# A change to a kernel

A Trainium2 kernel in raw Bass. Each change is traced through the code before it is run; then its result is given, and at the end why.

## The inputs

From the reference program:

~~~python
D_MODEL = 2048
BATCH = 1
SEQ = 512
DEPTH = 1
GRID_W = 64
CTX_LEN = 256
MLA_HEADS = 8
MLA_NOPE = 128
MLA_ROPE = 64
MLA_QK_DIM = MLA_NOPE + MLA_ROPE
MLA_V = 128
MLA_Q_RANK = 512
MLA_KV_RANK = 256
NA_HEADS = 8
NA_HEAD_DIM = 128
NA_KH = 8
NA_KW = 16
MLA_OUT = MLA_HEADS * MLA_V
NA_WIDTH = NA_HEADS * NA_HEAD_DIM
MIX_WIDTH = MLA_OUT + NA_WIDTH
IN_MLA = MLA_Q_RANK + MLA_KV_RANK + MLA_ROPE
IN_WIDTH = IN_MLA + 3 * NA_WIDTH
N_EXPERTS = 16
EC_CAPACITY_FACTOR = 2
D_EXPERT = 1024
ROPE_THETA = 10000.0
EPS = 1e-6
Q_BLOCK = 128
N_MOD = 6
MLA_SCALE = MLA_QK_DIM ** -0.5
NA_SCALE = NA_HEAD_DIM ** -0.5
kernel_name = "hybrid_mla_natten_ec_moe_dit"
_drawn_inputs = setup_inputs
def setup_inputs(seed: int = 0) -> dict:
    key = jax.random.key(seed)
    ks = jax.random.split(key, 32)
    f32 = jnp.float32
    D = D_MODEL
    def nrm(k, shape, scale):
        return jax.random.normal(k, shape, f32) * scale
    def gain(k, shape):
        return 1.0 + 0.02 * jax.random.normal(k, shape, f32)
    return {
        "x": nrm(ks[0], (BATCH, SEQ, D), 1.0),
        "c": nrm(ks[1], (BATCH, D), 1.0),
        "ctx": nrm(ks[2], (BATCH, CTX_LEN, D), 1.0),
        "c_ctx": nrm(ks[3], (D,), 1.0),
        "w_mod": nrm(ks[4], (DEPTH, D, N_MOD * D), 0.5 * D ** -0.5),
        "b_mod": nrm(ks[5], (DEPTH, N_MOD * D), 0.01),
        "g_norm1": gain(ks[6], (DEPTH, D)),
        "w_in": nrm(ks[7], (DEPTH, D, IN_WIDTH), D ** -0.5),
        "g_qa": gain(ks[8], (DEPTH, MLA_Q_RANK)),
        "w_qb": nrm(ks[9], (DEPTH, MLA_Q_RANK, MLA_HEADS * MLA_QK_DIM), MLA_Q_RANK ** -0.5),
        "g_kva": gain(ks[10], (DEPTH, MLA_KV_RANK)),
        "w_kvb": nrm(ks[11], (DEPTH, MLA_KV_RANK, MLA_HEADS * (MLA_NOPE + MLA_V)), MLA_KV_RANK ** -0.5),
        "g_q_mla": gain(ks[12], (DEPTH, MLA_QK_DIM)),
        "g_k_mla": gain(ks[13], (DEPTH, MLA_QK_DIM)),
        "g_q_na": gain(ks[14], (DEPTH, NA_HEAD_DIM)),
        "g_k_na": gain(ks[15], (DEPTH, NA_HEAD_DIM)),
        "rpb_na": nrm(ks[16], (DEPTH, NA_HEADS, 2 * NA_KH - 1, 2 * NA_KW - 1), 0.1),
        "g_out_mla": gain(ks[17], (DEPTH, MLA_OUT)),
        "g_out_na": gain(ks[18], (DEPTH, NA_WIDTH)),
        "w_out": nrm(ks[19], (DEPTH, MIX_WIDTH, D), MIX_WIDTH ** -0.5),
        "g_norm2": gain(ks[20], (DEPTH, D)),
        "w_router": nrm(ks[21], (DEPTH, D, N_EXPERTS), D ** -0.5),
        "w_gate": nrm(ks[22], (DEPTH, N_EXPERTS, D, D_EXPERT), D ** -0.5),
        "w_up": nrm(ks[23], (DEPTH, N_EXPERTS, D, D_EXPERT), D ** -0.5),
        "w_down": nrm(ks[24], (DEPTH, N_EXPERTS, D_EXPERT, D), D_EXPERT ** -0.5),
    }
def setup_inputs(seed=0):
    import zlib
    import numpy as np
    out = dict(_drawn_inputs(seed))
    spreads = {}
    factors = {'b_mod': 3.359,
     'g_norm1': 8.0,
     'g_qa': 8.0,
     'g_kva': 8.0,
     'g_q_mla': 8.0,
     'g_k_mla': 8.0,
     'g_q_na': 8.0,
     'g_k_na': 8.0,
     'rpb_na': 8.0,
     'g_out_mla': 8.0,
     'g_out_na': 8.0,
     'g_norm2': 8.0}
    for name, (base, spread) in spreads.items():
        noise = np.random.default_rng([zlib.crc32(name.encode()), seed]).standard_normal(out[name].shape)
        drawn = base * np.exp(spread * noise) if base else spread * noise
        out[name] = __import__('jax').numpy.asarray(drawn.astype(out[name].dtype))
    for name, factor in factors.items():
        out[name] = (out[name] * factor).astype(out[name].dtype)
    return out
~~~

## The kernel

This version passes the check below. Parts that the changes do not touch are left out, as marked.

~~~python
from contextlib import ExitStack
import numpy as np
import concourse.bass as bass
from concourse import mybir
F32 = mybir.dt.float32
F32R = mybir.dt.float32r
U32 = mybir.dt.uint32
ALU = mybir.AluOpType
ACT = mybir.ActivationFunctionType
AX = mybir.AxisListType
P = 128
D = 2048
KD = D // P
SEQ = 512
CTX = 256
TOK = SEQ + CTX
LT = SEQ // P
AT = TOK // P
GRID_W = 64
ROWS = SEQ // GRID_W
HEADS = 8
NOPE = 128
ROPE = 64
# ... lines 24 to 32 left out
N_EXP = 16
# ... lines 34 to 38 left out
NB = 512
MODB = D // NB
NEG = -3.0e38
KF = F_EXP // P
PAIRS = N_EXP // 2
PRE = 10
PIECES = KD + KF
KV_N = IN_MLA - Q_RANK
KEYS_2 = TOK // 2
QKV_N = Q_RANK // P * QK + KV_RANK // P * (NOPE + VD)
SLOT_AT = [12, 4, 5, 0, 2, 6, 7, 1, 3, 8]
ACC_SLOTS = (7, 8)
FIRST_SLOTS = list(range(PRE))
SECOND_SLOTS = [a for a in FIRST_SLOTS if a != ACC_SLOTS[0]]
RING_SLOTS = [a for a in FIRST_SLOTS if a not in ACC_SLOTS]
ARENA_KB = 208
SLOT_OF_PIECE = FIRST_SLOTS + SECOND_SLOTS
while len(SLOT_OF_PIECE) < PAIRS * PIECES:
    SLOT_OF_PIECE += RING_SLOTS
SCRATCH = 2048
# ... lines 59 to 65 stand in the diff
WIN = P + 2 * HALO
NA_KEYS = SEQ + 2 * HALO
NA_CHUNKS = NA_KEYS // P + CTX // P
UNITS = 2 * LT
KQ = 4
N_BLOCKS = 6
W_KV = 4
W_NA = 8
# ... lines 74 to 93 left out
BLOCK_AT = [SLOTS.index((W_NA + 4 * b, 0)) for b in range(N_BLOCKS)]
# ... lines 95 to 115 left out
def mod_schedule():
    total = sum(slot_time(s) for s in range(MOD_FIRST, MOD_LAST))
    done, at, plan = 0, 0.0, {}
# ... lines 119 to 121 left out
        plan[s] = list(range(done, upto))
# ... lines 123 to 131 left out
MOD_GROUP = 4
# ... lines 133 to 143 left out
FIRST_A = {1: 0, 2: 2, 3: 4, 5: 7}
FIRST_B = {1: 1, 2: 3, 3: 5, 4: 6, 5: 8, 6: 9}
# ... lines 146 to 151 stand in the diff
    plan = []
    for h in range(HEADS):
        g = h + 1
        proj_a, proj_b, turns_at = (FIRST_A, FIRST_B, FIRST_TURNS) if h == 0 else (PROJ_A, PROJ_B, TURNS)
        for u in range(UNITS):
            n = UNITS * h + u
            turns = turns_at.get(u, ()) if g < HEADS else ()
# ... lines 159 to 170 left out
            if g == HEADS:
                plan.append(("early", u // EARLY, u % EARLY))
            if n >= 1:
                plan.append(("turn", (n - 1) // UNITS, (n - 1) % UNITS))
            plan.append(("exp", h, u))
            if g < HEADS and u < 2:
                plan.append((("wkv_hi", "wkv_lo")[u], g, 0))
# ... lines 178 to 185 stand in the diff
    plan += [("turn", h, last), ("out_turn", h, last - 1)] + rest[2:4]
    plan += [("pv", h, last), ("mix_low", h, last - 1)] + rest[4:]
    return plan + [("out_turn", h, last), ("mix_low", h, last)] + [(kind, 1, c) for c in range(SPLITS) for kind in ("split_hi", "split_lo")]
PLAN = attention_plan()
def first_prep(s):
    at = s - BLOCK_AT[5]
    if at < 0:
        return []
    steps = []
    if at in (2, 3):
        steps.append((("ckv_hi", "ckv_lo")[at - 2], 0, 0))
    if at in (4, 5):
# ... lines 198 to 204 left out
def out_plan():
    plan, rows = [], 0
    for n in range(8 * LT):
        plan.append(("project", n // LT, n % LT))
        for lag, kind in ((1, "x1_turn"), (2, "route")):
# ... lines 210 to 218 left out
class Arena:
    def __init__(self, tensor):
        self.tensor = tensor
    def take(self, at, *dims):
        at = int(at)
# ... lines 224 to 230 left out
def build_layer(nc, t, out):
    ctx = ExitStack()
    with ctx:
# ... lines 234 to 237 left out
        def sem(name):
            return ctx.enter_context(nc.semaphore(name))
# ... lines 240 to 246 left out
        K = 256
        arena = Arena(sb("arena", [P, ARENA_KB * K]))
        arena_at = nc.sbuf_base - 4 * ARENA_KB * K
        def own(name, at, *dims, dt=F32R):
            return nc.alloc_sbuf_tensor_at(name, [P, *dims], dt, offset=arena_at + 4 * int(at))[:]
# ... lines 252 to 272 left out
        w_lo = [own(f"wl{i}", (144.5 + 8 * i) * K, KQ * NB) for i in range(3)]
        w_hi = [own(f"wh{i}", (168.5 + 8 * i) * K, KQ * NB) for i in range(2)]
        stage = [arena.take((184.5 + 2 * i) * K, NB) for i in range(3)]
        mix_hi = own("mix_hi", 0, KD, SEQ)
        mix_lo = own("mix_lo", 32 * K, KD, SEQ)
        wo_raw = [own(f"wor{i}", (64 + 32 * i) * K, KD // 2, NB, dt=F32) for i in range(2)]
        wo_lo = [own(f"wol{i}", (64 + 32 * i) * K, KD // 2, NB) for i in range(2)]
# ... lines 280 to 287 stand in the diff
        qkv_at = (110.5 * K, 193.5 * K)
# ... lines 289 to 291 left out
        wkv_lo = [own(f"wkvl{i}", a + Q_RANK // P * QK, KV_RANK // P, NOPE + VD) for i, a in enumerate(qkv_at)]
        wkv_hi = [own(f"wkvh{i}", a * K, KV_RANK // P, NOPE + VD) for i, a in enumerate((205.5, 159))]
        na_at = (135.5 * K, 162.5 * K)
# ... lines 295 to 300 stand in the diff
        biased = arena.take(180.5 * K, WIN + CTX)
        probsT_n = arena.take(182.5 * K, 4, P)
        probsT_m = arena.take(184.5 * K, AT, P)
        o_sb = arena.take(187.5 * K, 2, VD)
# ... lines 305 to 310 stand in the diff
        junk_d = arena.take(144 * K, NB)
        lgT = arena.take(146 * K, 2, P)
        x1 = arena.take(160 * K, LT, D)
# ... lines 314 to 316 left out
        moe_row = [arena.take(16 * s * K, 2 * D) for s in SLOT_AT]
# ... lines 318 to 329 left out
        def const(name, *dims):
            at, n = CONST_AT[name]
# ... lines 332 to 339 left out
        gk_nope, gq_nope, gqn, gkn, gout = (const(n) for n in ("gk_nope", "gq_nope", "gqn", "gkn", "gout"))
        bcol, bcol2 = const("bcol"), const("bcol2")
        slot_no, token_no = const("slot_no"), const("token_no", LT, 2)
        ones = sb("ones", [P, P])
        ccol = sb("ccol", [P, 2, KD])
# ... lines 345 to 350 stand in the diff
        shift2 = modcol2[:, 0:KD]
# ... lines 352 to 355 left out
        w_router = const("cos2", KD, N_EXP)
# ... lines 357 to 360 left out
        lbrow = sb("lbrow", [1, N_EXP])
        lbias = sb("lbias", [P, N_EXP])
        logits = sb("logits", [P, LT, N_EXP])
        probs_r = sb("probs_r", [P, LT, N_EXP])
        picked_t = logits
# ... lines 366 to 383 left out
        SM = ps("SM", [P, 1024])
        SN = ps("SN", [P, 512])
        TM = ps("TM", [P, 1024])
        TN = ps("TN", [P, 512])
        MJ = ps("MJ", [P, 512])
        TR = ps("TR", [P, 512])
# ... lines 390 to 394 left out
        SM2 = [SM[:, c * NB:c * NB + KEYS_2] for c in range(2)]
        SM_KEYS = SM[:].rearrange("p (a b) -> p a b", b=NB)[:, :, 0:KEYS_2]
        MODBANK, RSTD_BANK = (POOL6[4], POOL6[5]), POOL6[3]
# ... lines 398 to 421 left out
        na_in = [sem(f"na_in{i}") for i in range(2)]
        bias_in = [sem(f"bias_in{i}") for i in range(2)]
        mj_full, mj_taken, mj_squared, m_msd, m_rsd, m_nrmd, m_rope = (
# ... lines 425 to 431 stand in the diff
            sem(n) for n in ("pv_full", "o_set", "o_free", "ot_full", "mix_high", "mix_low"))
        wo_in = [sem(f"wo_in{i}") for i in range(2)]
        wo_high, wo_low = sem("wo_high"), sem("wo_low")
# ... lines 435 to 452 stand in the diff
            sem(n) for n in ("silu_done", "act_done", "at2_full", "at2_free", "y_done"))
# ... lines 454 to 464 left out
        def wait_spilled(eng, count):
            for i in range(3):
                eng.wait_ge(spilled[i], 16 * len(range(i, count, 3)))
# ... lines 468 to 474 left out
        def moe_slot(n):
            return SLOT_OF_PIECE[n]
# ... lines 477 to 484 stand in the diff
        @block.sync
        def _(sp):
            def load_w(w):
                if w >= 3:
                    wait_used(sp, w - 3)
                if w < W_KV:
                    src = t["w_qa"][w]
                elif w < W_NA:
                    src = t["w_kv"][w - W_KV]
                else:
                    src = t["w_na"][(w - W_NA) // 4, (w - W_NA) % 4]
                n = src.shape[1]
                sp.dma_start(w_raw[w % 3][:, 0:n], src).then_inc(wr_in[w % 3], 16)
            for kq in range(4):
                sp.dma_start(xT[:, 4 * kq:4 * kq + 4, :], t["tokens_t"][kq].rearrange("p (k n) -> p k n", n=TOK)).then_inc(tok_in[kq], 16)
# ... lines 500 to 524 left out
            def load_bias(g):
                sp.dma_start(bias_w[g % 2][:], t["bias"][g].rearrange("p (t n) -> p t n", n=WIN)).then_inc(bias_in[g % 2], 16)
            def load_na(g):
# ... lines 528 to 530 left out
                sp.dma_start(na_qT[a], qT_d[g]).then_inc(s, 16)
                sp.dma_start(na_kT[a][:, HALO:HALO + SEQ], kT_d[g, :, 0:SEQ]).then_inc(s, 16)
                sp.dma_start(na_kT[a][:, NA_KEYS:NA_KEYS + CTX], kT_d[g, :, SEQ:TOK]).then_inc(s, 16)
# ... lines 534 to 536 left out
                sp.dma_start(na_v[a][0:HALO, 1 + inner, :], v_d[SEQ - HALO:SEQ, cols]).then_inc(s, 16)
                sp.dma_start(na_v[a][:, NA_CHUNKS - 2:NA_CHUNKS, :], v_d[SEQ:TOK, cols].rearrange("(c p) d -> p c d", p=P)).then_inc(s, 16)
            def load_w_out(p):
                sp.dma_start(wo_raw[p % 2], t["w_out"][p // 2, p % 2].rearrange("p (k n) -> p k n", n=NB)).then_inc(wo_in[p % 2], 16)
# ... lines 541 to 556 left out
            sp.wait_ge(tq_full, V_ACC)
            wait_spilled(sp, V_ACC - Q_ACC + AT)
# ... lines 559 to 571 stand in the diff
            sp.wait_ge(m_nrmd, AT * HEADS)
            sp.wait_ge(pv_full, UNITS * (HEADS - 1))
            load_w_out(1)
            sp.wait_ge(modrow_out, 16)
            sp.dma_start(gate1_b[:], modrow_d[0:1, :].partition_broadcast(P)).then_inc(res_in, 16)
            sp.wait_ge(m_rope, LT * HEADS)
            sp.dma_start(w_router, t["w_router"].rearrange("p (k e) -> p k e", e=N_EXP)).then_inc(router_in, 16)
            sp.dma_start(tri, t["tri"]).then_inc(router_in, 16)
            sp.wait_ge(ot_full, UNITS * HEADS)
            sp.wait_ge(o_free, UNITS * HEADS)
            sp.dma_start(x1[:], t["tokens"].rearrange("(t p) n -> p t n", p=P)).then_inc(res_in, 16)
            def moe_load(n):
                sp.dma_start(moe_row[moe_slot(n)], moe_piece(n // PIECES, n % PIECES)).then_inc(moe_in[moe_slot(n)], 16)
            sp.wait_ge(tr_free, PREP * HEADS)
# ... lines 586 to 600 left out
            for n in range(5, PRE - 1):
                moe_load(n)
# ... lines 603 to 615 stand in the diff
                cols = slice(b * NB, (b + 1) * NB)
                for tile in range(LT):
                    sp.wait_ge(acc_done, 16 * (PAIRS - 1) + LT * b + tile + 1)
# ... lines 619 to 621 left out
        def _(pe):
# ... lines 623 to 673 left out
            for tile in range(AT):
                pe.wait_ge(diag_set, tile + 1)
                dst = RSTD_BANK[:, tile * P:(tile + 1) * P] if tile < LT else TR[:, (tile - LT) * P:(tile - LT + 1) * P]
# ... lines 677 to 693 left out
            def turn(n):
# ... lines 695 to 697 left out
                if n < LT:
                    src = [norm_q[n % 2][:, i * P:(i + 1) * P] for i in range(4)]
                elif n < Q_ACC:
                    src = [norm_kv[n % 2][:, i * P:(i + 1) * P] for i in range(2)]
                else:
                    src = [na_nrm[n % 2][:, i, :] for i in range(4)]
# ... lines 704 to 788 left out
            def scores(h, u):
                n, tile, a = UNITS * h + u, u // 2, h % 2
                cols = slice(tile * P, (tile + 1) * P)
                if u == 0:
                    pe.wait_ge(tr_free, PREP * (h + 1) - 1)
# ... lines 794 to 797 left out
                if u % 2 == 0:
                    if n >= 2:
                        pe.wait_ge(exp_done, n - 1)
# ... lines 801 to 807 stand in the diff
                            half = slice(c * ROPE, (c + 1) * ROPE)
                            mm = pe.matmul(SM2[c][:, keys], m_q2T[a][half, cols], m_k2T[a][half, keys], start=False, stop=(part == 1))
                else:
                    if u == 1:
# ... lines 812 to 820 stand in the diff
                pe.wait_ge(exp_done, n + 1)
# ... lines 822 to 825 left out
                src, dst, chunks = (probs_m, TM, AT) if u % 2 == 0 else (probs_n, TN, 4)
# ... lines 827 to 845 left out
            def project(p, tile, steps):
# ... lines 847 to 851 left out
                for i in steps:
                    k = (p % 2) * (KD // 2) + i
                    if tile == 0 and i % 2 == 0:
                        pe.wait_ge(wo_low, SPLITS * p + i // 2 + 1)
                    if p == 0 and i == HEADS - 1:
                        pe.wait_ge(mix_low, UNITS * i + 2 * tile + 1)
                    if p == 1 and i == HEADS - 1 and tile == 0:
                        pe.wait_ge(mix_low, UNITS * HEADS)
# ... lines 860 to 864 left out
            for kind, h, i in PLAN:
                if kind == "early":
                    if i == 0:
                        pe.wait_ge(mj_taken if h == 0 else tr_free, PREP * HEADS)
                    pe.wait_ge(mix_low, UNITS * i + 2 * h + 1)
# ... lines 870 to 882 left out
            def turn_x1(nb, tile):
# ... lines 884 to 889 left out
                for i in range(4):
                    k = 4 * nb + i
                    mm = pe.transpose(TR[:, i * P:(i + 1) * P], x1[:, tile, k * P:(k + 1) * P], ident[:])
                mm.then_inc(xt_full, 1)
            def route(nb, tile):
# ... lines 895 to 901 stand in the diff
                                   start=(r == 0), stop=(nb == MODB - 1), skip_group_check=True)
# ... lines 903 to 910 left out
            def keep_clock(n):
                for i in range(n):
                    pe.matmul(TM[:, NB:NB + P], ident[:], ones[:], start=True, stop=True)
            def shift_part():
                pe.wait_ge(router_in, 32)
                pe.wait_ge(route_set, 2)
# ... lines 917 to 926 stand in the diff
                if tile >= 2:
                    pe.wait_ge(at_free, tile - 1)
                pe.transpose(AFF[tile % 2][0:N_EXP, 0:P], probs_r[:, tile, 0:N_EXP], ident[:]).then_inc(at_full, 1)
            for kind, a, tile in OUT_PLAN:
# ... lines 931 to 952 left out
                elif kind == "soft" and tile >= 2:
# ... lines 954 to 956 left out
            turn_aff(LT - 2)
# ... lines 958 to 975 stand in the diff
                    pe.wait_ge(member_set, 1)
# ... lines 977 to 979 left out
                if k >= KD // 2:
                    if k == KD // 2:
                        pe.wait_ge(rows_set, 1)
                    at = (k - KD // 2) * P
                    pe.transpose((TR, MJ)[k % 2][:, 0:P], rows_0[:, at:at + P], ident[:]).then_inc(xt2_full, 1)
# ... lines 985 to 989 left out
            def gather(pair, q):
# ... lines 991 to 996 left out
                dst = (TR, MJ)[q % 2]
# ... lines 998 to 1030 left out
            def spread(pair, b, lo, hi):
# ... lines 1032 to 1035 left out
                for tile in range(lo, hi):
# ... lines 1037 to 1039 left out
                    rows, dst = memberT[:, tile * P:(tile + 1) * P], (SN, TN)[m % 2][:]
                    pe.matmul(dst, rows, y_hi[b % 2], start=True, stop=False)
                    pe.matmul(dst, rows, y_lo[b % 2], start=False, stop=True).then_inc(add_full, 1)
            GU = [SM[:, 0:512], SM[:, 512:1024], TM[:, 0:512], TM[:, 512:1024]]
            def gate_up(pair, k):
                n = PIECES * pair + k
                pe.wait_ge(moe_in[moe_slot(n)], moe_count(n))
                w = moe_w[moe_slot(n)]
                for b in range(4):
                    if pair and k == 0:
                        pe.wait_ge(y_done, 4 * pair - 3 + b)
                    for e in range(2):
# ... lines 1052 to 1059 stand in the diff
                    pe.wait_ge(acc_done, 16 * (PAIRS - 1))
                if j >= 2:
                    pe.wait_ge(gate2_set, j - 1)
# ... lines 1063 to 1074 stand in the diff
                    for i in range(4):
                        f = 4 * q + i
                        mm = pe.transpose(SN[:, i * P:(i + 1) * P] if q == 0 else TN[:, i * P:(i + 1) * P],
                                          act_on[pair][:, f * P:(f + 1) * P], ident[:])
# ... lines 1079 to 1086 stand in the diff
                for j in range(4):
                    f = 4 * (i % 2) + j
# ... lines 1089 to 1091 left out
                mm.then_inc(moe_used, 1)
# ... lines 1093 to 1129 left out
        def _(sc):
# ... lines 1131 to 1185 left out
            def turned(n):
# ... lines 1187 to 1196 left out
                else:
# ... lines 1198 to 1203 left out
                    gain, dst = (gqn, qT_d) if b < 2 else (gkn, kT_d)
# ... lines 1205 to 1342 left out
            for kind, a, tile in OUT_PLAN:
# ... lines 1344 to 1348 left out
                if (kind, a) == ("route", MODB - 1):
                    sc.wait_ge(x1_add, LT * (2 * MODB - 1) + tile + 1)
                    sc.dma_start(x1_block(MODB - 1, tile), x1[:, tile, D - NB:D]).then_inc(x1_out, 16)
# ... lines 1352 to 1361 left out
            for pair in range(PAIRS):
# ... lines 1363 to 1367 left out
                if pair == PAIRS - 1:
                    for j in range(MODB):
                        sc.wait_ge(sum_gated, 2 * LT * (j + 1))
# ... lines 1371 to 1377 stand in the diff
                    sc.activation(act_on[pair][:, b * NB:(b + 1) * NB], SM[:, b * NB:(b + 1) * NB], ACT.Silu).then_inc(silu_done, 1)
                for b in range(3):
                    high_rows(pair, b)
            high_rows(PAIRS - 1, 3)
        @block.gpsimd
        def _(po):
            po.memset(ones[:], 1.0).then_inc(filled, 1)
# ... lines 1385 to 1392 left out
            def rotate(dst, rows, tile, scratch, done, n0, twice=False):
                half = ROPE // 2
                po.tensor_tensor(scratch[:, 0, :], rows, cos2[:, tile, :], ALU.mult).then_inc(done, 1)
                po.tensor_tensor(scratch[:, 1, 0:half], rows[:, half:ROPE], sin2[:, tile, 0:half], ALU.mult).then_inc(done, 1)
                po.tensor_tensor(scratch[:, 1, half:ROPE], rows[:, 0:half], sin2[:, tile, half:ROPE], ALU.mult).then_inc(done, 1)
# ... lines 1398 to 1451 left out
            def pads(a):
                po.memset(na_kT[a][:, 0:HALO], 0.0).then_inc(pads_set, 1)
                po.memset(na_kT[a][:, HALO + SEQ:NA_KEYS], 0.0).then_inc(pads_set, 1)
# ... lines 1455 to 1457 left out
                po.memset(na_v[a][HALO:P, SEQ // P, :], 0.0).then_inc(pads_set, 1)
                po.wait_ge(pads_set, PADS * a + 4)
            po.wait_ge(const_in, 16)
            for s in range(S_FROM, S_TO):
# ... lines 1462 to 1470 left out
                    pads(0)
# ... lines 1472 to 1482 stand in the diff
            root(g_ms, g_rs, g_rsd, 2 * LT)
            for tile in range(LT):
                one = slice(tile, tile + 1)
                po.wait_ge(e_sumd, tile + 1)
                po.tensor_scalar(e_ms[:, one], e_sum[:, one], 1.0 / D, EPS, ALU.mult, ALU.add).then_inc(e_msd, 1)
# ... lines 1488 to 1499 left out
        def _(ve):
# ... lines 1501 to 1611 left out
            def take_sums(q):
# ... lines 1613 to 1615 left out
                ve.tensor_copy(modrow[:], MJ[:]).then_inc(mc_free, 1)
            def take_turned_sums(q):
                ve.wait_ge(mc_full, mod_sums_at(q) + 1)
                at = MOD_GROUP * (MOD_GROUP * q - MODB)
# ... lines 1620 to 1623 left out
            def low_latents():
                ve.wait_ge(kv_high, 1)
                ve.tensor_tensor(ckv_lo, ckvT, ckv_hi.bitcast(F32), ALU.subtract).then_inc(kv_low, 1)
            def low_wkv(g):
                ve.wait_ge(kv_high, g + 2)
                ve.tensor_tensor(wkv_lo[g % 2], wkv[g % 2], wkv_hi[g % 2].bitcast(F32), ALU.subtract).then_inc(kv_low, 1)
            def norm_prep(g, i):
                ve.wait_ge(m_rsd, PREP * g + i + 1)
                ve.wait_ge(mj_taken, PREP * g + i + 1)
# ... lines 1633 to 1635 left out
                ve.tensor_scalar(both, kpe_rot[:, i - LT, :].unsqueeze(1).broadcast_to([P, 2, ROPE]), one, None,
                                 ALU.mult).then_inc(m_nrmd, 1)
# ... lines 1638 to 1653 stand in the diff
                for table, gain in ((cos2, gq_b[:, NOPE:QK]), (sin2[:, :, 0:half], gq_b[:, NOPE + half:QK]),
                                    (sin2[:, :, half:ROPE], gq_b[:, NOPE:NOPE + half])):
# ... lines 1656 to 1767 left out
            def take_logits(tile):
# ... lines 1769 to 1771 left out
                ve.tensor_copy(lgT[:, tile % 2, :], MJ[:, tile * P:(tile + 1) * P]).then_inc(lg_take, 1)
# ... lines 1773 to 1790 left out
            def take_aff(tile):
                n = P // ROWS
                ve.wait_ge(at_full, tile + 1)
                dst = affT[0:N_EXP, :].rearrange("e (r c) -> e c r", c=GRID_W)[:, n * tile:n * tile + n, :]
                ve.tensor_copy(dst, AFF[tile % 2][0:N_EXP, 0:P].rearrange("e (c r) -> e c r", r=ROWS)).then_inc(at_free, 1)
# ... lines 1796 to 1804 left out
            for kind, a, tile in OUT_PLAN:
# ... lines 1806 to 1816 stand in the diff
                    if (a, tile) == (2 * MODB - 1, LT - 1):
                        last_squares()
# ... lines 1819 to 1825 stand in the diff
                    if tile < LT - 1:
# ... lines 1827 to 1837 left out
            for r in range(CAP // 8):
                eight = slice(8 * r, 8 * r + 8)
# ... lines 1840 to 1842 left out
                ve.wait_ge(top_step, 2 * r + 1)
# ... lines 1844 to 1857 stand in the diff
                    ve.wait_ge(mt_full, pair)
                ve.tensor_tensor(member.rearrange("p t (e s) -> p t e s", s=CAP),
                                 slot_no.unsqueeze(1).unsqueeze(1).broadcast_to([P, LT, 2, CAP]),
                                 slot_t[:, :, 2 * pair:2 * pair + 2].unsqueeze(3).broadcast_to([P, LT, 2, CAP]),
                                 ALU.is_equal).then_inc(member_set, 1)
            def members_ahead():
                ve.wait_ge(e_rsd, 2 * LT)
                ve.tensor_copy(token_no[:, :, 1], e_rs).then_inc(idx_set, 1)
                ve.tensor_tensor(member_1.rearrange("p t (e s) -> p t e s", s=CAP),
                                 slot_no.unsqueeze(1).unsqueeze(1).broadcast_to([P, LT, 2, CAP]),
                                 slot_t[:, :, 2:4].unsqueeze(3).broadcast_to([P, LT, 2, CAP]),
                                 ALU.is_equal).then_inc(member_set, 1)
            def take_index(pair):
                ve.wait_ge(idx_full, pair + 1)
                ve.tensor_copy(rows_rs[pair], SN[:, 1:2])
                ve.tensor_copy(rows_idx[pair], SN[:, 0:1]).then_inc(idx_set, 1)
# ... lines 1874 to 1877 left out
            def take_xsT(pair, q):
                ve.wait_ge(xt2_full, KD + 4 * (pair - 1) + q + 1)
                src = (TR, MJ)[q % 2]
# ... lines 1881 to 1884 left out
            def take_rows(pair):
                ve.wait_ge(ix_full, pair + 1)
                for e in range(2):
                    rows = slice(64 * e, 64 * e + CAP)
                    ve.tensor_copy(g_now[rows, pair % 2:pair % 2 + 1], TR[rows, 2 * pair + e:2 * pair + e + 1]).then_inc(pay_set, 1)
            def scaled_rows(pair, b):
                ve.wait_ge(moe_used, PIECES * pair + KD + 2 * b + 2)
                src = (SM, TM)[b // 2][:, (b % 2) * NB:(b % 2 + 1) * NB]
# ... lines 1893 to 1900 left out
            def accumulate(pair, b, lo, hi):
                cols = slice(b * NB, (b + 1) * NB)
                for tile in range(lo, hi):
                    m = 16 * pair + LT * b + tile
                    src, dst = (SN, TN)[m % 2][:], acc[tile][:, cols]
                    ve.wait_ge(add_full, m + 1)
                    if pair == 0:
                        ve.tensor_copy(dst, src).then_inc(acc_done, 1)
                    else:
                        ve.wait_ge(acc_done, m - 15)
                        ve.tensor_tensor(dst, dst, src, ALU.add).then_inc(acc_done, 1)
            def gate_sum(j):
# ... lines 1913 to 1917 left out
                for tile in range(LT):
                    dst, done = acc[tile][:, cols], 2 * (LT * j + tile)
                    ve.wait_ge(acc_done, 16 * (PAIRS - 2) + LT * j + tile + 1)
                    ve.tensor_tensor(dst, dst, (SN, TN)[j % 2][:], ALU.mult).then_inc(sum_gated, 1)
                    ve.wait_ge(sum_gated, done + 1)
                    ve.scalar_tensor_tensor(dst, x1[:, tile, cols], e_inv[:, tile:tile + 1], dst, ALU.mult, ALU.add).then_inc(sum_gated, 1)
# ... lines 1924 to 1935 left out
            for pair in range(PAIRS):
# ... lines 1937 to 1942 left out
                if more:
# ... lines 1944 to 1949 stand in the diff
                    ve.wait_ge(at2_full, 2 * pair + q + 1)
                    ve.tensor_copy(actT[:, 4 * q:4 * q + 4, :], (SN, TN)[q][:].rearrange("p (a b) -> p a b", b=P)).then_inc(at2_free, 1)
# ... lines 1952 to 1984 left out
CONST_AT = {}
# ... lines 1986 to 2070 left out
~~~

## The check

Each version is built for the chip and then run in the instruction-level simulator with its race detector on. The run must end, and the outputs must be finite and agree with the reference within bounds. A version can fail by a data race, a semaphore race, a deadlock, NaN or inf, wrong values, a read of memory that it has not written, or a refusal by the build. The simulator fills memory that was never written with NaN and refuses most reads of bytes that still belong to an earlier tile.

## Change 1, to the kernel above

~~~diff
--- before.py
+++ after.py
@@ -59,7 +59,6 @@
 HALF = D // 2
 assert ROWS == NA_KH and P % ROWS == 0
 MOD_RING = 6
-BY_HALVES = 4
 MOD_K = KD // (2 * MODB)
 W_AHEAD = {0: 1, 2: 2, 4: 3}
 HALO = NA_KW // 2 * ROWS
@@ -146,6 +145,8 @@
 FIRST_TURNS = {2: (0, 1), 3: (2, 3), 4: (4, 5), 5: (6,), 6: (7, 8), 7: (9,)}
 PREP = LT + AT
 SPLITS = 4
+NA_SPLIT = {3: 0, 4: 1, 5: 2}
+NA_PASSES = range(1, HEADS - 2)
 PADS = 4
 EARLY = HEADS - 1
 def attention_plan():
@@ -178,8 +179,11 @@
             plan += [("prep_turn", g, i) for i in turns[1:]]
             if n >= 2:
                 plan.append(("out_turn", (n - 2) // UNITS, (n - 2) % UNITS))
-            if h == 2 and u <= SPLITS:
-                plan += [("split_lo", 0, u - 1)] * (u > 0) + [("split_hi", 0, u)] * (u < SPLITS)
+            if g in NA_PASSES and u in NA_SPLIT:
+                plan.append(("na_split", g, NA_SPLIT[u]))
+            at = n - UNITS * 6 - SPLITS
+            if 0 <= at <= SPLITS:
+                plan += [("split_lo", 0, at - 1)] * (at > 0) + [("split_hi", 0, at)] * (at < SPLITS)
     h, last = HEADS - 1, UNITS - 1
     rest = [("early", n // EARLY, n % EARLY) for n in range(UNITS, 2 * EARLY)]
     plan += [("mix_low", h, last - 2), ("pv", h, last - 1)] + rest[0:2]
@@ -280,8 +284,10 @@
         wo_hi = [own(f"woh{i}", (80 + 32 * i) * K, KD // 2, NB) for i in range(2)]
         m_at = (96 * K, 144.5 * K)
         m_qT = [arena.take(a, SEQ) for a in m_at]
+        q_hi = [own(f"q_hi{i}", a, SEQ) for i, a in enumerate(m_at)]
         m_q2T = [arena.take(a + 2 * K, SEQ) for a in m_at]
         m_kT = [arena.take(a + 4 * K, TOK) for a in m_at]
+        k_hi = [own(f"k_hi{i}", a + 4 * K, TOK) for i, a in enumerate(m_at)]
         m_k2T = [arena.take(a + 7 * K, KEYS_2) for a in m_at]
         m_kv = [arena.take(a + 8.5 * K, AT, NOPE + VD) for a in m_at]
         m_v = [a[:, :, NOPE:NOPE + VD] for a in m_kv]
@@ -295,6 +301,10 @@
         na_qT = [arena.take(a, SEQ) for a in na_at]
         na_kT = [arena.take(a + 2 * K, NA_KEYS + CTX) for a in na_at]
         na_v = [arena.take(a + 5.5 * K, NA_CHUNKS, NA_D) for a in na_at]
+        na_q_lo = [own(f"na_ql{i}", a, SEQ) for i, a in enumerate(na_at)]
+        na_k_lo = [own(f"na_kl{i}", a + 2 * K, NA_KEYS + CTX) for i, a in enumerate(na_at)]
+        na_q_hi = [own(f"na_qh{i}", (64 + 5.5 * i) * K, SEQ) for i in range(2)]
+        na_k_hi = [own(f"na_kh{i}", (66 + 5.5 * i) * K, NA_KEYS + CTX) for i in range(2)]
         bias_w = [arena.take(a * K, LT, WIN) for a in (116, 171.5)]
         probs_m = arena.take(175.5 * K, TOK)
         probs_n = arena.take(178.5 * K, WIN + CTX)
@@ -305,6 +315,11 @@
         junk_c = arena.take(188.5 * K, VD)
         m_nrm = arena.take(190.5 * K, 3, NOPE + 2 * ROPE)
         junk_m = arena.take(198.5 * K, QK)
+        q_lo = {g: own(f"q_lo{g}", (80 + 5 * (g % 2)) * K, SEQ) for g in range(1, HEADS - 2)}
+        k_lo = {g: [own(f"k_lo{g}_{c}", (82 + 5 * (g % 2) + 1.5 * c) * K, KEYS_2) for c in range(2)] for g in range(1, HEADS - 2)}
+        q_lo[HEADS - 2] = own("q_lo_6", 14 * K, SEQ)
+        k_lo[HEADS - 2] = [own("k_lo_6a", 30 * K, KEYS_2), own("k_lo_6b", 46 * K, KEYS_2)]
+        k_lo[HEADS - 1] = [own("k_lo_7a", 161 * K, KEYS_2), own("k_lo_7b", 189 * K, KEYS_2)]
         gate1_b = arena.take(128 * K, D)
         gated = [arena.take((136 + 2 * i) * K, NB) for i in range(2)]
         x1T = [arena.take((140 + 2 * i) * K, 4, P) for i in range(2)]
@@ -345,6 +360,7 @@
         cexp = sb("cexp", [P, 2, KD])
         csil = sb("csil", [P, KD, 32])
         memberT = nc.alloc_sbuf_tensor_at("memberT", [P, SEQ], F32R, offset=nc.sbuf_base - 4 * KD * 32)[:]
+        q_lo[HEADS - 1] = nc.alloc_sbuf_tensor_at("q_lo_7", [P, SEQ], F32R, offset=nc.sbuf_base - 4 * KD * 32)[:]
         mul1 = sb("mul1", [P, KD, 2])
         modcol2 = sb("modcol2", [P, 2 * KD])
         mul2 = sb("mul2", [P, KD])
@@ -425,7 +441,7 @@
             sem(n) for n in ("mj_full", "mj_taken", "mj_squared", "m_msd", "m_rsd", "m_nrmd", "m_rope"))
         tr_full, tr_free = sem("tr_full"), sem("tr_free")
         gains_set = sem("gains_set")
-        kv_high, kv_low = sem("kv_high"), sem("kv_low")
+        kv_high, kv_low, nope_high, na_part = sem("kv_high"), sem("kv_low"), sem("nope_high"), sem("na_part")
         s_full, mx_part, mx_done, exp_done = sem("s_full"), sem("mx_part"), sem("mx_done"), sem("exp_done")
         t_full, pt_a, pt_d, rinv_done = sem("t_full"), sem("pt_a"), sem("pt_d"), sem("rinv_done")
         pv_full, o_set, o_free, ot_full, mix_high, mix_low = (
@@ -435,18 +451,16 @@
         g_rsd = sem("g_rsd")
         res_in, router_in = sem("res_in"), sem("router_in")
         y_full, y_free, x1_add = sem("y_full"), sem("y_free"), sem("x1_add")
-        route_set, lb_full, lb_set = sem("route_set"), sem("lb_full"), sem("lb_set")
+        route_set, few_full, few_set = sem("route_set"), sem("few_full"), sem("few_set")
         xt_full, xt_free, lg_part, lg_take, lg_full = (sem(n) for n in ("xt_full", "xt_free", "lg_part", "lg_take", "lg_full"))
         e_sqd, e_sumd, e_msd, e_rsd = (sem(n) for n in ("e_sqd", "e_sumd", "e_msd", "e_rsd"))
         lg_step, lg_exp, lg_rec, lg_aff, at_full, at_free = (
             sem(n) for n in ("lg_step", "lg_exp", "lg_rec", "lg_aff", "at_full", "at_free"))
         out_done = sem("out_done")
         top_step, x1_scaled = sem("top_step"), sem("x1_scaled")
-        pick_set, pick_full = sem("pick_set"), sem("pick_full")
         member_set, ix_full = sem("member_set"), sem("ix_full")
         moe_in = [sem(f"moe_in{i}") for i in range(PRE - 4)] + load_in
-        gate_used = sem("gate_used")
-        moe_used = sem("moe_used")
+        moe_used, blocks_done = sem("moe_used"), sem("blocks_done")
         gate2_full, gate2_set, sum_gated, pay_set = sem("gate2_full"), sem("gate2_set"), sem("sum_gated"), sem("pay_set")
         xt2_full, xt2_free = sem("xt2_full"), sem("xt2_free")
         silu_done, act_done, at2_full, at2_free, y_done = (
@@ -477,8 +491,7 @@
         def moe_before(n):
             return max(m for m in range(n) if SLOT_OF_PIECE[m] == SLOT_OF_PIECE[n])
         def moe_count(n):
-            halved = SLOT_OF_PIECE[PRE:min(n + 1, PRE + BY_HALVES)].count(SLOT_OF_PIECE[n])
-            return 16 * (SLOT_OF_PIECE[:n + 1].count(SLOT_OF_PIECE[n]) + halved + (moe_slot(n) >= PRE - 4))
+            return 16 * (SLOT_OF_PIECE[:n + 1].count(SLOT_OF_PIECE[n]) + (moe_slot(n) >= PRE - 4))
         def moe_piece(pair, i):
             return t["w_gate_up"][pair, i] if i < KD else t["w_down"][pair, i - KD]
         block = ctx.enter_context(nc.Block())
@@ -559,13 +572,14 @@
             load_na(0)
             wait_used(sp, NW - 1)
             load_bias(1)
-            load_w_out(0)
             wait_spilled(sp, N_ACC - Q_ACC)
             load_na(1)
             for g in range(2, HEADS):
                 sp.wait_ge(mj_full, PREP * (g - 1))
                 load_qkv(g)
                 sp.wait_ge(pv_full, UNITS * (g - 1))
+                if g == HEADS - 1:
+                    load_w_out(0)
                 load_bias(g)
                 load_na(g)
             sp.wait_ge(mj_full, PREP * HEADS)
@@ -603,13 +617,7 @@
             sp.wait_ge(x1_add, LT * 2 * MODB)
             sp.wait_ge(lg_part, LT * MODB)
             moe_load(PRE - 1)
-            for n in range(PRE, PRE + BY_HALVES):
-                dst, src = moe_row[moe_slot(n)], moe_piece(n // PIECES, n % PIECES)
-                sp.wait_ge(gate_used, moe_before(n) + 1)
-                sp.dma_start(dst[:, 0:D], src[:, 0:D]).then_inc(moe_in[moe_slot(n)], 16)
-                sp.wait_ge(moe_used, moe_before(n) + 1)
-                sp.dma_start(dst[:, D:2 * D], src[:, D:2 * D]).then_inc(moe_in[moe_slot(n)], 16)
-            for n in range(PRE + BY_HALVES, PAIRS * PIECES):
+            for n in range(PRE, PAIRS * PIECES):
                 sp.wait_ge(moe_used, moe_before(n) + 1)
                 moe_load(n)
             for b in range(MODB):
@@ -801,7 +809,13 @@
                     for c in range(2):
                         if u == 0 and c == 1:
                             pe.wait_ge(tr_free, PREP * (h + 1))
-                        pe.matmul(SM2[c], m_qT[a][:, cols], m_kT[a][:, c * KEYS_2:(c + 1) * KEYS_2], start=True, stop=False)
+                        keys = slice(c * KEYS_2, (c + 1) * KEYS_2)
+                        if h == 0:
+                            pe.matmul(SM2[c], m_qT[a][:, cols], m_kT[a][:, keys], start=True, stop=False)
+                        else:
+                            pe.matmul(SM2[c], q_hi[a][:, cols], k_hi[a][:, keys], start=True, stop=False)
+                            pe.matmul(SM2[c], q_hi[a][:, cols], k_lo[h][c], start=False, stop=False)
+                            pe.matmul(SM2[c], q_lo[h][:, cols], k_hi[a][:, keys], start=False, stop=False)
                     for part in range(2):
                         keys = slice(part * KEYS_2 // 2, (part + 1) * KEYS_2 // 2)
                         for c in range(2):
@@ -812,9 +826,15 @@
                         pe.wait_ge(na_in[a], 112 * (h // 2 + 1))
                     if n >= 2:
                         pe.wait_ge(mx_done, n - 1)
-                    q = na_qT[a][:, cols]
-                    pe.matmul(SN[:, 0:WIN], q, na_kT[a][:, tile * P:tile * P + WIN], start=True, stop=True)
-                    mm = pe.matmul(SN[:, WIN:WIN + CTX], q, na_kT[a][:, NA_KEYS:NA_KEYS + CTX], start=True, stop=True)
+                    if u == 1 and h in NA_PASSES:
+                        pe.wait_ge(na_part, 6 * h)
+                    for dst, keys in ((SN[:, 0:WIN], slice(tile * P, tile * P + WIN)), (SN[:, WIN:WIN + CTX], slice(NA_KEYS, NA_KEYS + CTX))):
+                        if h in NA_PASSES:
+                            pe.matmul(dst, na_q_hi[a][:, cols], na_k_hi[a][:, keys], start=True, stop=False)
+                            pe.matmul(dst, na_q_hi[a][:, cols], na_k_lo[a][:, keys], start=False, stop=False)
+                            mm = pe.matmul(dst, na_q_lo[a][:, cols], na_k_hi[a][:, keys], start=False, stop=True)
+                        else:
+                            mm = pe.matmul(dst, na_qT[a][:, cols], na_kT[a][:, keys], start=True, stop=True)
                 mm.then_inc(s_full, 1)
             def turn_probs(h, u):
                 n = UNITS * h + u
@@ -895,7 +915,7 @@
                 r = LT * nb + tile
                 pe.wait_ge(xt_free, r + 1)
                 if r == 0:
-                    pe.wait_ge(lb_set, 2)
+                    pe.wait_ge(few_set, 2)
                 for i in range(4):
                     k = 4 * nb + i
                     mm = pe.matmul(MJ[32 * i:32 * i + N_EXP, tile * P:(tile + 1) * P], w_route[:, k, :], x1T[r % 2][:, i, :],
@@ -917,10 +937,10 @@
                 pe.wait_ge(y_free, 1)
                 for k in range(KD):
                     mm = pe.matmul(MJ[0:1, 128:128 + N_EXP], shift2[:, k:k + 1], w_router[:, k, :], start=(k == 0), stop=(k == KD - 1))
-                mm.then_inc(lb_full, 1)
+                mm.then_inc(few_full, 1)
             def spread_shift():
-                pe.wait_ge(lb_set, 1)
-                pe.matmul(MJ[:, 160:160 + N_EXP], ones[0:1, :], lbrow[:], start=True, stop=True).then_inc(lb_full, 1)
+                pe.wait_ge(few_set, 1)
+                pe.matmul(MJ[:, 160:160 + N_EXP], ones[0:1, :], lbrow[:], start=True, stop=True).then_inc(few_full, 1)
             def turn_aff(tile):
                 pe.wait_ge(lg_aff, tile + 1)
                 pe.wait_ge(y_free, LT * 2 * MODB - 4)
@@ -958,18 +978,18 @@
             keep_clock(7)
             turn_aff(LT - 1)
             keep_clock(56)
-            pe.wait_ge(pick_set, 1)
+            pe.wait_ge(few_set, 3)
             for tile in range(LT):
                 mm = pe.transpose(SN[:, tile * N_EXP:(tile + 1) * N_EXP], picked[:, tile * P:(tile + 1) * P], ident[0:N_EXP, 0:N_EXP])
-            mm.then_inc(pick_full, 1)
+            mm.then_inc(few_full, 1)
             keep_clock(1)
-            pe.wait_ge(pick_set, 2)
+            pe.wait_ge(few_set, 4)
             pe.wait_ge(router_in, 32)
             flat = picked_t[:].rearrange("p a b -> p (a b)")
             for i in range(LT):
                 mm = pe.matmul(TN[:, i * N_EXP:LT * N_EXP], ones[:] if i else tri[:], flat[:, 0:(LT - i) * N_EXP],
                                start=(i == 0), stop=(i == LT - 1))
-            mm.then_inc(pick_full, 1)
+            mm.then_inc(few_full, 1)
             keep_clock(4)
             def gather_first(k):
                 if k == 0:
@@ -1052,8 +1072,8 @@
                         mm = pe.matmul(GU[b][64 * e:64 * e + CAP, :], xsT[:, k, 64 * e:64 * e + CAP],
                                        w[:, 2 * (b // 2) + e, (b % 2) * NB:(b % 2 + 1) * NB],
                                        start=(k == 0), stop=(k == KD - 1))
-                    if n < BY_HALVES and b == 1:
-                        mm.then_inc(gate_used, 1)
+                    if k == KD - 1 and b in (1, 2):
+                        mm.then_inc(blocks_done, 1)
                 mm.then_inc(moe_used, 1)
             def spread_gate2(j):
                 if j == 0:
@@ -1063,12 +1083,12 @@
                 row = slice(P // MOD_GROUP * j, P // MOD_GROUP * j + 1)
                 pe.matmul((SN, TN)[j % 2][:], ones[row, :], modrow[row, :], start=True, stop=True).then_inc(gate2_full, 1)
             def turn_act(pair, more):
-                pe.wait_ge(act_done, 2 * (pair + 1))
                 if pair == 0:
                     pe.wait_ge(idx_set, 3)
                 if not more:
                     pe.wait_ge(gate2_set, MODB)
                 for q in range(2):
+                    pe.wait_ge(act_done, 2 * pair + q + 1)
                     if pair:
                         pe.wait_ge(at2_free, 2 * pair)
                         pe.wait_ge(acc_done, 16 * pair)
@@ -1079,8 +1099,8 @@
                     mm.then_inc(at2_full, 1)
             def down(pair, i):
                 n = PIECES * pair + KD + i
-                if i == 0:
-                    pe.wait_ge(at2_free, 2 * pair + 2)
+                if i < 2:
+                    pe.wait_ge(at2_free, 2 * pair + i + 1)
                 pe.wait_ge(moe_in[moe_slot(n)], moe_count(n))
                 w = moe_wd[moe_slot(n)]
                 b = i // 2
@@ -1371,7 +1391,7 @@
                         sc.copy(gate2_b[:, j * NB:(j + 1) * NB], (SN, TN)[j % 2][:]).then_inc(gate2_set, 1)
                 sc.wait_ge(mt_full, pair + 1)
                 sc.copy(memberT, MJ[:]).then_inc(mt_set, 1)
-                sc.wait_ge(moe_used, PIECES * pair + KD)
+                sc.wait_ge(blocks_done, 2 * pair + 1)
                 if pair:
                     sc.wait_ge(at2_full, 2 * pair)
                 for b in range(2):
@@ -1472,11 +1492,22 @@
                 for kind, g, i in first_prep(s):
                     if kind == "proj":
                         root_prep(g, i)
+            def split_na(g, i):
+                a, n = g % 2, 6 * (g - 1) + 2 * i
+                part = slice((i - 1) * 448, i * 448)
+                raw, hi, lo = ((na_kT[a][:, part], na_k_hi[a][:, part], na_k_lo[a][:, part]) if i else (na_qT[a], na_q_hi[a], na_q_lo[a]))
+                if i == 0:
+                    po.wait_ge(na_in[a], 112 * (g // 2 + 1))
+                po.tensor_copy(hi, raw).then_inc(na_part, 1)
+                po.wait_ge(na_part, n + 1)
+                po.tensor_tensor(lo, raw, hi.bitcast(F32), ALU.subtract).then_inc(na_part, 1)
             po.wait_ge(acc_full, N_ACC)
             pads(1)
             for kind, g, i in PLAN:
                 if kind == "proj":
                     root_prep(g, i)
+                elif kind == "na_split":
+                    split_na(g, i)
             po.wait_ge(g_rsd, 1)
             po.tensor_scalar(g_ms, g_ss, 1.0 / (HEADS * VD), EPS, ALU.mult, ALU.add).then_inc(g_rsd, 1)
             po.wait_ge(g_rsd, 2)
@@ -1638,16 +1669,30 @@
             def turned_prep(g, i):
                 a = g % 2
                 ve.wait_ge(tr_full, PREP * g + i + 1)
+                m = PREP * (g - 1) + i
                 if i < LT:
                     cols = slice(i * P, (i + 1) * P)
-                    ve.tensor_copy(m_qT[a][:, cols], TR[:, 0:P])
-                    ve.tensor_copy(m_q2T[a][:, cols], TR[:, P:2 * P]).then_inc(tr_free, 1)
+                    if g == 0:
+                        ve.tensor_copy(m_qT[a][:, cols], TR[:, 0:P])
+                        ve.tensor_copy(m_q2T[a][:, cols], TR[:, P:2 * P]).then_inc(tr_free, 1)
+                        return
+                    ve.tensor_copy(q_hi[a][:, cols], TR[:, 0:P]).then_inc(nope_high, 1)
+                    ve.tensor_copy(m_q2T[a][:, cols], TR[:, P:2 * P])
+                    ve.wait_ge(nope_high, m + 1)
+                    ve.tensor_tensor(q_lo[g][:, cols], TR[:, 0:P], q_hi[a][:, cols].bitcast(F32), ALU.subtract).then_inc(tr_free, 1)
                 else:
                     cols = slice((i - LT) * P, (i - LT + 1) * P)
                     c, at = divmod((i - LT) * P, KEYS_2)
                     half = slice(c * ROPE, (c + 1) * ROPE)
-                    ve.tensor_scalar(m_kT[a][:, cols], TR[:, 0:P], gk_nope[:, 0:1], None, ALU.mult)
-                    ve.tensor_copy(m_k2T[a][half, at:at + P], TR[half, P:2 * P]).then_inc(tr_free, 1)
+                    if g == 0:
+                        ve.tensor_scalar(m_kT[a][:, cols], TR[:, 0:P], gk_nope[:, 0:1], None, ALU.mult)
+                        ve.tensor_copy(m_k2T[a][half, at:at + P], TR[half, P:2 * P]).then_inc(tr_free, 1)
+                        return
+                    ve.tensor_scalar(k_hi[a][:, cols], TR[:, 0:P], gk_nope[:, 0:1], None, ALU.mult).then_inc(nope_high, 1)
+                    ve.tensor_copy(m_k2T[a][half, at:at + P], TR[half, P:2 * P])
+                    ve.wait_ge(nope_high, m + 1)
+                    ve.scalar_tensor_tensor(k_lo[g][c][:, at:at + P], TR[:, 0:P], gk_nope[:, 0:1], k_hi[a][:, cols].bitcast(F32),
+                                            ALU.mult, ALU.subtract).then_inc(tr_free, 1)
             def gain_tables():
                 ve.wait_ge(kpe_done, LT)
                 half = ROPE // 2
@@ -1806,11 +1851,11 @@
                 if kind == ("project" if a < 2 * MODB - 1 else "project_end"):
                     residual(a, tile)
                     if (a, tile) == (1, 0):
-                        ve.wait_ge(lb_full, 1)
-                        ve.tensor_copy(lbrow[:], MJ[0:1, 128:128 + N_EXP]).then_inc(lb_set, 1)
+                        ve.wait_ge(few_full, 1)
+                        ve.tensor_copy(lbrow[:], MJ[0:1, 128:128 + N_EXP]).then_inc(few_set, 1)
                     if (a, tile) == (1, 1):
-                        ve.wait_ge(lb_full, 2)
-                        ve.tensor_copy(lbias[:], MJ[:, 160:160 + N_EXP]).then_inc(lb_set, 1)
+                        ve.wait_ge(few_full, 2)
+                        ve.tensor_copy(lbias[:], MJ[:, 160:160 + N_EXP]).then_inc(few_set, 1)
                     if tile in (1, 2) and 1 <= a < 2 * MODB - 1:
                         for c in (2 * tile - 2, 2 * tile - 1):
                             low_w_out(a + 1, c)
@@ -1819,7 +1864,7 @@
                         square_sum(tile)
                     if a == 2 * MODB - 1 and tile >= 1:
                         if tile == 1:
-                            ve.wait_ge(lb_set, 2)
+                            ve.wait_ge(few_set, 2)
                         soft(tile - 1)
                 elif kind == "route" and a == MODB - 1:
                     take_logits(tile)
@@ -1844,14 +1889,14 @@
                 ve.match_replace(scores_e, topv[:, eight], scores_e, -1.0).then_inc(top_step, 1)
             ve.wait_ge(top_step, 2 * CAP // 8)
             ve.tensor_scalar(picked.rearrange("e (c r) -> e c r", r=ROWS), scores_e.rearrange("e (r c) -> e c r", c=GRID_W), -1.0, None,
-                             ALU.is_equal).then_inc(pick_set, 1)
-            ve.wait_ge(pick_full, 1)
-            ve.tensor_copy(picked_t[:], SN[:, 0:LT * N_EXP].rearrange("p (a b) -> p a b", b=N_EXP)).then_inc(pick_set, 1)
-            ve.wait_ge(pick_full, 2)
-            ve.wait_ge(pick_set, 2)
+                             ALU.is_equal).then_inc(few_set, 1)
+            ve.wait_ge(few_full, 3)
+            ve.tensor_copy(picked_t[:], SN[:, 0:LT * N_EXP].rearrange("p (a b) -> p a b", b=N_EXP)).then_inc(few_set, 1)
+            ve.wait_ge(few_full, 4)
+            ve.wait_ge(few_set, 4)
             ve.tensor_tensor(slot_t[:], TN[:, 0:LT * N_EXP].rearrange("p (a b) -> p a b", b=N_EXP), picked_t[:],
-                             ALU.mult).then_inc(pick_set, 1)
-            ve.wait_ge(pick_set, 3)
+                             ALU.mult).then_inc(few_set, 1)
+            ve.wait_ge(few_set, 5)
             def members(pair):
                 if pair:
                     ve.wait_ge(ix_full, pair)
@@ -1944,6 +1989,10 @@
                     members(pair + 1)
                 for b in range(2):
                     ve.wait_ge(silu_done, 2 * pair + b + 1)
+                    if b == 0:
+                        ve.wait_ge(blocks_done, 2 * pair + 2)
+                    else:
+                        ve.wait_ge(moe_used, PIECES * pair + KD)
                     cols = slice(b * NB, (b + 1) * NB)
                     ve.tensor_tensor(act_on[pair][:, cols], TM[:, cols], act_on[pair][:, cols], ALU.mult).then_inc(act_done, 1)
                 for q in range(2):
~~~

### Trace

1. The diff, hunk by hunk.
- Constants: `BY_HALVES` goes; `NA_SPLIT` and `NA_PASSES` (1 to 5) arrive.
- `PLAN`: `na_split` entries are added, and piece-0 splits move to n = 52..56.
- Arena: `q_hi`/`k_hi` alias `m_qT`/`m_kT`; `na_*_lo` alias the raw NA tiles; `na_*_hi` sit at 64 KB; `q_lo`/`k_lo` sit at several places, one over `csil`.
- Semaphores: five removed (`lb_full`, `lb_set`, `pick_set`, `pick_full`, `gate_used`), five added (`nope_high`, `na_part`, `few_full`, `few_set`, `blocks_done`).
- Sync: `load_w_out(0)` moves to g = 7; half-piece loads are dropped.
- PE: three-pass scores; finer waits in `turn_act` and `down`; `blocks_done` increments.
- ScalarE and VectorE: SiLU and its product wait on `blocks_done`.
- Pool: `split_na`. VectorE: `turned_prep` writes high and low halves.

2. NA high tiles. `na_q_hi` is 512 words (2 KB) at 64 and 69.5 KB. `NA_KEYS + CTX` = 640 + 256 = 896 words (3.5 KB), at 66 and 71.5 KB. They cover 64..75, inside `wo_raw[0]` (64..80). Does the weight load overwrite them? It now follows `sp.wait_ge(pv_full, UNITS * (g - 1))` with g = 7, so 48 units are complete, which are heads 0..5. The last split head is 5, so its reads precede the load.

3. First use of that range: `split_na(1, 0)` waits for 112 on `na_in[1]`. `load_na(1)` follows `wait_used(sp, NW - 1)`, the same wait that guarded the old `load_w_out(0)`. The range is therefore as free as it was for the DMA.

4. `split_na` counts. g=1: copy makes 1, wait 1, subtract makes 2; then 3, 4; then 5, 6. PE waits `6 * h` = 6. g=3: n starts at 12 and ends at 18 = 6*3. g=5 ends at 30. The increments come from one FIFO queue, and every core handles the same partitions of raw, hi and lo, so no other core's bytes are read. Key parts 0..448 and 448..896 cover all 896 columns. Halo columns are zeroed by `pads`; lo becomes 0 - 0, so raw heads 6 and 7 still find zeros.

5. Reuse of the NA buffers. The load of g=3 into a=1 waits for pv_full 16, so heads 0 and 1 are complete, and scores(1,1) had waited for `na_part` 6. Pool's in-place writes are ordered before the DMA. `split_na(3,0)` waits for 224 on `na_in[1]`, so `na_q_hi[1]` is not overwritten under head 1's reads.

6. Could Pool block at `na_split` while PE needs a later `root_prep`? At h = g-1, u = 3, Pool needs pv of head g-2. The plan emits `out_turn` for n-2, which uses pv results, so the last pv of head g-2 lies ahead of u = 3 except where omitted plan lines decide. Those pv units need only Pool work that comes earlier in the plan. No cycle shows.

7. MLA low tiles. For g 1..5, `q_lo` is 80..82 or 85..87 and `k_lo` adds 2 x 1.5 KB, ending at 85 or 90. `wo_hi[0]` is 80..96, written by `split_hi` from n = 52. Its raw operand arrives only after pv_full 48, beyond the last read by scores(5). First write: `turned_prep(1, 0)` at h=0 follows PE's tr_full 11. The same call also writes `m_at[1]` at 144.5, over `w_lo[0]`, so the input phase is over there. The earlier owner of 80..90 is in omitted lines.

8. Head 6: `q_lo` at 14..16 is `mix_hi` index 7; `k_lo` at 30..31.5 is `mix_hi` index 15, and 46..47.5 is `mix_lo` index 7. `project` waits tie i = 7 to head 7. Head 7's mix writes follow its PE turns, issued after scores(6). `early` uses steps 0..6 only, so index 7 is not read early.

9. Head 7: `k_lo` at 161..162.5 lies between `wkv_hi[1]` (159..161) and `na_at[1]` (162.5). The other, 189..190.5, lies between `junk_c` (ends 189) and `m_nrm` (190.5). `x1` at 160 loads after ot_full 64. `q_lo_7` is 2 KB over `csil` (16*32*4 = 2048 B). VectorE's modulation steps are planned over input slots, before head 6's PE work; `memberT` is written in the expert phase.

10. `turned_prep`: m = 10(g-1)+i, one `nope_high` increment per call, then a wait for m+1. g=1,i=0: 1; g=1,i=9: 10; g=7,i=9: 70. `tr_free` sits on the last instruction, after all TR reads. Operands: one PSUM input, TR, plus SBUF `q_hi`; the Trainium skill's PSUM page limits VectorE to one PSUM tensor input, and this respects it. `scores` waits for all but i=9 before c=0, and for i=9 before c=1; `k_lo[h][0]` needs key tiles 0..2 only.

11. PSUM groups. In SN each of the two column groups runs start, middle, stop before the next start. The PSUM page says a start clears bits of the bank and not data, so the first group's finished sums survive. SM2 holds one start per bank, then adds.

12. Weight split timing: `split_lo` 0..3 come at n = 53..56. `early` step 6 needs wo_low 4 at n = 62. It is met.

13. `few_*`: few_full 1, 2, then 3, 4; few_set 1, 2, then 3 (picked), 4 (`picked_t`), 5 (`slot_t`). Every wait matches its increment.

14. Experts. Blocks 1 and 2 at k = 15 increment `blocks_done`: 2p+1 after SM, 2p+2 after TM's first bank. Could PE see a next-pair confusion? Pair p+1's increments come after `down`, which follows both products. SiLU reads SM's banks while PE writes TM; the first product reads TM bank 0 while PE writes bank 1. The second waits for `moe_used` PIECES*p+16. These are different banks. Where `act_on` lies is omitted; its write is now slightly earlier.

15. `turn_act` q=0 uses columns 0..512 and waits act_done 2p+1; q=1 waits 2p+2, so `down` cannot overwrite SM/TM early. `down` i=0 reads f 0..3 (at2_free 2p+1), i=1 reads f 4..7 (2p+2).

16. Whole-piece loads: piece 10 in slot 0 waits moe_used 1; `moe_count(10)` is 16*2, matching two loads. The removed `gate_used` wait was weaker than the kept one.

17. Weighing: no fault found. The riskiest new access is `q_lo[1]` at 85 KB during head 0, closed by `ve.wait_ge(tr_full, PREP * g + i + 1)`; omitted owners leave some doubt. The forecast is a pass.

Verdict before the run: it passes the check (chance of passing: 81 in 100).

### Result

The version read memory that it had not written, or went out of bounds.

~~~text
RuntimeError: Attempt to read data for sbuf tensor arena (id: 6) accessed memory that's potentially conflicting with
  - na_kl1_85 (line 255, 
~~~

## Trying a fix

The message is cut after line 255, the allocation inside `own`. A read through `arena` met bytes that `na_kl1` wrote last. Split heads 1, 3 and 5 use a=1. `split_na(1, 1)` and `split_na(1, 2)` write `na_k_lo[1]` over all 896 columns. The reload for head 3 writes 64..575 and 640..895 only; `pads(1)` ran once. So 0..63 and 576..639 remain `na_kl1` bytes when `split_na(3, 1)` copies 0..447. Step 4 counted zero values but missed this ownership. Head 4 repeats it for a=0; heads 6 and 7 would read such halos raw. The new in-place subtract set it off. The halos must stay raw: low halves are zero there, so neither writing nor multiplying them loses anything. Repeated memsets would need new ordering for unsplit heads.

~~~diff
--- before.py
+++ after.py
@@ -832,5 +832,7 @@
                         if h in NA_PASSES:
                             pe.matmul(dst, na_q_hi[a][:, cols], na_k_hi[a][:, keys], start=True, stop=False)
-                            pe.matmul(dst, na_q_hi[a][:, cols], na_k_lo[a][:, keys], start=False, stop=False)
+                            low = keys if keys.start == NA_KEYS else slice(max(keys.start, HALO), min(keys.stop, HALO + SEQ))
+                            pe.matmul(dst[:, low.start - keys.start:low.stop - keys.start], na_q_hi[a][:, cols], na_k_lo[a][:, low],
+                                      start=False, stop=False)
                             mm = pe.matmul(dst, na_q_lo[a][:, cols], na_k_hi[a][:, keys], start=False, stop=True)
                         else:
@@ -1495,10 +1497,13 @@
             def split_na(g, i):
                 a, n = g % 2, 6 * (g - 1) + 2 * i
-                part = slice((i - 1) * 448, i * 448)
-                raw, hi, lo = ((na_kT[a][:, part], na_k_hi[a][:, part], na_k_lo[a][:, part]) if i else (na_qT[a], na_q_hi[a], na_q_lo[a]))
+                part = slice(0, HALO + SEQ) if i == 1 else slice(HALO + SEQ, NA_KEYS + CTX)
+                low = slice(part.start + HALO, part.stop)
+                raw, hi, lo = ((na_kT[a][:, part], na_k_hi[a][:, part], na_k_lo[a][:, low]) if i else (na_qT[a], na_q_hi[a], na_q_lo[a]))
                 if i == 0:
                     po.wait_ge(na_in[a], 112 * (g // 2 + 1))
                 po.tensor_copy(hi, raw).then_inc(na_part, 1)
                 po.wait_ge(na_part, n + 1)
+                if i:
+                    raw, hi = na_kT[a][:, low], na_k_hi[a][:, low]
                 po.tensor_tensor(lo, raw, hi.bitcast(F32), ALU.subtract).then_inc(na_part, 1)
             po.wait_ge(acc_full, N_ACC)
~~~

Low writes now cover 64..575 and 640..895, exactly the columns each load replaces, so the halos keep their `arena` zeros for all heads. High copies still cover 896 columns, and `na_part` still rises by 6 per head. The middle product uses 192 columns at the edge tiles, inside an open group as the rope products already do. A second fault hidden behind this refusal, perhaps in an omitted owner, is the main risk. Chance of passing: 77 in 100.

The patched version passed the check.

The pass confirms that keeping low halves off the halos cures the refusal; it neither identifies the first reader nor tests the hunks singly, and the patched version was not run on a chip. No wait is added. Only products with zero low halves go, and no part of the change is lost. "The halos must stay raw" is too strong: re-zeroing them through `na_kT` before every raw read, properly ordered, would also serve.

## Why change 1 failed

The deciding rule is the stated check's refusal to read bytes that still belong to an earlier tile. It goes by the tensor that wrote last, not by the value. Before the change the halos were written through `na_kT` alone, so setting them once in `pads` was enough. By the code only the checker objects: the halos hold 0 - 0 = 0, ordered behind earlier waits. The patch therefore meets the ownership rule and mends no wrong value.

The trace in hindsight. Step 4 went wrong. It says "lo becomes 0 - 0, so raw heads 6 and 7 still find zeros". The values are right, but it did not ask under which name they were last written. It also looked only to heads 6 and 7, although `split_na(3, 1)` reads raw halo columns earlier.

Step 5 noted "Pool's in-place writes are ordered before the DMA" without comparing the DMA's columns with the 896 that were overwritten. `na_kT[a][:, HALO:HALO + SEQ]` and `na_kT[a][:, NA_KEYS:NA_KEYS + CTX]` leave out 128 columns, and `pads(1)` stands once, before the plan loop. Those lines, with the stated refusal, showed the failure.

Step 17 consequently named the wrong riskiest access, `q_lo[1]`. The patched version leaves that placement unchanged.

To carry over. When a second tensor is laid over a reused buffer, list the columns each reload rewrites. Any column initialised once, such as halo padding, passes to the new name if that name writes it, and most later reads of it under the old one are refused, even if its value is right, unless the old name has written it again first.
